# A change to a kernel

A Trainium2 kernel in raw Bass. Each change is traced through the code before it is run; then its result is given, and at the end why.

## The inputs

From the reference program:

~~~python
D_MODEL = 2048
BATCH = 1
SEQ = 256
DEPTH = 1
MIX_WIDTH = D_MODEL
MLA_WIDTH = D_MODEL // 2
HGRN_WIDTH = MIX_WIDTH - MLA_WIDTH
MLA_HEADS = 8
MLA_V_DIM = MLA_WIDTH // MLA_HEADS
MLA_NOPE_DIM = 128
MLA_ROPE_DIM = 64
MLA_Q_RANK = D_MODEL // 4
MLA_KV_RANK = D_MODEL // 8
ROPE_BASE = 10000.0
Q_BLOCK = 128
HGRN_HEADS = 8
HGRN_KEY_DIM = 128
HGRN_VAL_DIM = HGRN_WIDTH // HGRN_HEADS
HGRN_QK_WIDTH = HGRN_HEADS * HGRN_KEY_DIM
HGRN_CHUNK = 64
D_FF = 4 * D_MODEL
NORM_EPS = 1e-6
N_MOD = 6
IN_WIDTH = MLA_Q_RANK + MLA_KV_RANK + MLA_ROPE_DIM + 3 * HGRN_QK_WIDTH + 2 * HGRN_WIDTH
GRID_W = 64
WIN_R = 8
WIN_C = 16
ATTN_HEADS = 8
HEAD_DIM = 128
D_ATTN = ATTN_HEADS * HEAD_DIM
D_CONV = D_MODEL // 2
CONV_WIDTH = 31
CONV_PAD = CONV_WIDTH // 2
D_FF_2 = -(-8 * D_MODEL // (3 * 256)) * 256
EPS = 1e-6
IN_SPLITS = [D_ATTN, D_ATTN, D_ATTN, D_CONV, D_CONV, D_MODEL, D_MODEL]
N_IN = sum(IN_SPLITS)
_drawn_inputs = setup_inputs
def setup_inputs(seed=0):
    out = dict(first_inputs(seed))
    for name, value in second_inputs(seed + 1).items():
        if name != "x":
            out[name + "_2"] = value
    return out
def setup_inputs(seed=0):
    import zlib
    import numpy as np
    out = dict(_drawn_inputs(seed))
    spreads = {}
    factors = {'post_mix_g': 2.77,
     'pre_mlp_g': 2.831,
     'post_mlp_g': 2.819,
     'q_norm_g': 8.0,
     'kv_norm_g': 5.683,
     'hgrn_norm_g': 12.739,
     'hgrn_lb_logits_fwd': 3.093,
     'hgrn_lb_logits_bwd': 3.414,
     'rpb_2': 2.677,
     'conv_ln_b_2': 3.74,
     'b_dw_2': 2.782}
    for name, (base, spread) in spreads.items():
        noise = np.random.default_rng([zlib.crc32(name.encode()), seed]).standard_normal(out[name].shape)
        drawn = base * np.exp(spread * noise) if base else spread * noise
        out[name] = __import__('jax').numpy.asarray(drawn.astype(out[name].dtype))
    for name, factor in factors.items():
        out[name] = (out[name] * factor).astype(out[name].dtype)
    return out
~~~

## The kernel

This version passes the check below. Parts that the changes do not touch are left out, as marked.

~~~python
from contextlib import ExitStack
import numpy as np
import concourse.bass as bass
from concourse import mybir
F32 = mybir.dt.float32
F32R = mybir.dt.float32r
I32 = mybir.dt.int32
U8 = mybir.dt.uint8
ALU = mybir.AluOpType
ACT = mybir.ActivationFunctionType
AX = mybir.AxisListType
P = 128
T = 256
D = 2048
DT = D // P
HEADS = 8
KT = 4
CW = 256
NK = 2
NW = 512
SLOTS = 4
MW = 1024
# ... lines 23 to 28 left out
EPS = 1e-6
# ... lines 30 to 40 left out
ROUND_TAPS = 10, 4, 17
# ... lines 42 to 59 left out
    half = ROPE // 2
# ... lines 61 to 84 left out
    def __init__(self, w, act, row_tile=0, row_tiles=DT, col0=0, width=CW, tiles=(0, P), out=None,
                 kind="plain", step=CW, tmp=None):
        self.w, self.act, self.row_tile, self.row_tiles = w, act, row_tile, row_tiles
        self.col0, self.width, self.tiles, self.out, self.kind = col0, width, tiles, out, kind
        self.step, self.tmp = step, tmp
        self.by_token = kind.startswith("tokens")
        depth = NK if self.by_token else KT
        self.chunks = [(k, min(depth, row_tiles - k)) for k in range(0, row_tiles, depth)]
class Phase:
    def __init__(self, name, iters, body, side=(), outer=False):
        self.name, self.iters, self.body, self.side = name, iters, body, list(side)
        self.chunks = [(b, k0, kn) for b, (lin, _, _) in enumerate(body) for k0, kn in lin.chunks]
        if outer:
            self.chunks.sort(key=lambda c: c[1])
        self.n_chunks = len(self.chunks)
        self.n_panels = len(body)
        self.slot_uses = [sum(j % SLOTS == s for j in range(self.n_chunks)) for s in range(SLOTS)]
# ... lines 102 to 105 left out
    for ph in phases:
        ph.piece0 = pieces
        assert ph.iters == 1 or len(ph.side) % MOD_SLOTS == 0
        pieces += len(ph.side) * ph.iters
def plan(phases, uses):
    chunks, uses, panels, extras, halves = 0, list(uses), 0, 0, 0
    last = [None] * SLOTS
    for ph in phases:
        ph.chunk0, ph.use0, ph.panel0, ph.extra0, ph.half0 = chunks, list(uses), panels, extras, halves
        ph.last_before = list(last)
        for s in range(SLOTS):
            uses[s] += ph.slot_uses[s] * ph.iters
        ph.n_extra = sum(EXTRA[lin.kind] for lin, _, _ in ph.body)
# ... lines 119 to 126 left out
def build(nc, d, out):
    ctx = ExitStack()
    with ctx:
        at = [-(-nc.sbuf_base // 32) * 32]
        SBUF_END = nc.sbuf_usable_end
        def place(name, shape, dt, offset=None):
            size = int(np.prod(shape[1:])) * {F32: 4, F32R: 4, I32: 4, U8: 1}[dt]
            size = -(-size // 32) * 32
            if offset is None:
                offset = at[0]
                at[0] += size
            assert offset + size <= SBUF_END, (name, offset, size)
            return nc.alloc_sbuf_tensor_at(name, shape, dt, offset=offset)
# ... lines 140 to 147 left out
        x_tok = place("x_tok", [P, 2, D], F32)
# ... lines 149 to 160 left out
        lb = place("lb", [P, 4, HEADS], F32)
        ring = place("ring", [P, 4, T], F32)
        rstd = place("rstd", [P, T], F32)
# ... lines 164 to 176 stand in the diff
        ident = consts[:, C_IDENT:C_IDENT + P]
        v_rows = place("v_rows", [P, V_TILES, P], F32, big + 2 * D * 4)
        masks_i = place("masks_i", [P, 2 * len(LEVELS) * P // 2], I32, big + (2 * D + V_TILES * P) * 4)
        xh_0 = place("xh_0", [P, 2, D], F32, big + 24 * size_tile)
        x_turned = place("x_turned", [P, DT, T], F32, big + 48 * size_tile)
        mod_acc_2 = place("mod_acc_2", [P, 2, MW], F32, big + 48 * size_tile)
        mod_acc = place("mod_acc", [P, 2, MW], F32, big + 64 * size_tile)
        mod_w = place("mod_w", [P, MOD_SLOTS, MW], F32, big + 72 * size_tile)
        scale_row = mod_acc[0:1, 1, 0:NW]
# ... lines 186 to 235 left out
        y_4 = place("y_4", [P, 2, D], F32, acts_at)
        row_4 = place("row_4", [P, D], F32, big + 2 * (D_FF2 // P) * size_tile)
# ... lines 238 to 253 left out
        w_or = lin(d["w_out"][0], acts[:, HEADS:], row_tile=HEADS, row_tiles=HEADS, width=NW, step=NW,
                   kind="tokens_add")
# ... lines 256 to 265 left out
        out_2 = lin(d["w_out_2"][0], acts, width=NW, step=NW, kind="tokens")
# ... lines 267 to 295 left out
        by_name = {ph.name: ph for ph in phases}
# ... lines 297 to 301 left out
        summed = sem("summed")
# ... lines 303 to 306 left out
        side_products = sem("side_products")
        mod_mm = sem("mod_mm")
        mods_done = sem("mods_done")
# ... lines 310 to 313 left out
        def freed(ph, it, j, first):
            if j >= SLOTS:
                return chunk_seq(ph, it, j - SLOTS) + 1
            if first:
# ... lines 318 to 323 stand in the diff
            return ph.piece0 + it * len(ph.side) + n
        def pieces_at(ph, j):
            return [(n, *piece) for n, (at_chunk, *piece) in enumerate(ph.side) if at_chunk == j]
        def side_all(name):
            ph = by_name[name]
            return ph.piece0 + len(ph.side) * ph.iters
# ... lines 330 to 342 left out
        def summed_all(name):
            ph = by_name[name]
            return ph.panel0 + ph.n_panels * ph.iters
# ... lines 346 to 352 left out
        class Count:
            def __init__(self, sem_, base=0):
                self.sem, self.base = sem_, base
# ... lines 356 to 360 left out
        def count(name, steps):
            if name not in shared:
                shared[name] = [sem(name), 0]
            c = Count(*shared[name])
            shared[name][1] += steps
            return c
        class Split:
            def __init__(self, src, tiles, dst):
                self.src, self.tiles, self.dst = src, tiles, dst
                self.hi = count("split_hi", tiles // 2)
                self.lo = count("split_lo", tiles // 2)
        class Attention:
            def __init__(self, v, v_tok, prob, prob_t, dst, scale, bias=None, lag=1):
                self.dst = dst
                self.lag = lag
                self.v, self.v_tok, self.prob, self.prob_t = v, v_tok, prob, prob_t
                self.scale, self.bias = scale, bias
                self.v_turned = count("att_v_turned", UNITS)
                self.v_moved = count("att_v_moved", 4)
                self.scores = count("att_scores", UNITS)
                self.biased = count("att_biased", UNITS if bias is not None else 0)
                self.maxed = count("att_maxed", 2 * UNITS)
                self.exped = count("att_exped", UNITS)
                self.inverted = count("att_inverted", UNITS)
                self.normed = count("att_normed", UNITS)
                self.turned = count("att_turned", UNITS)
                self.moved = count("att_moved", UNITS)
                self.out = count("att_out", HEADS)
# ... lines 389 to 396 stand in the diff
                self.first_half = count("first_half", 1)
                self.half_added = count("y_half_added", 1 if partial else 0)
                self.squared = count("y_squared", 8)
# ... lines 400 to 409 stand in the diff
                self.ring = count("h_ring", DT if shift else 0)
                self.hi = count("h_high", DT)
                self.lo = count("h_low", DT)
        row_3_landed, row_4_landed = sem("row_3_landed"), sem("row_4_landed")
        t_1 = Turn(xh_0, gains, (mods, 0), x_turned, 1)
        att1 = Attention(kv1[:, :, 1, :], v1_tok, prob1, prob1_t, att_out, MLA_SCALE, lag=2)
        o_1 = Tokens(y_1, row_1, gate_col, True)
        t_2 = Turn(xh_1, gains, (mods, 3 * DT))
        o_2 = Tokens(y_2, row_2, gate_col, True)
        t_3 = Turn(y_2, column("mix_pre_g_2", 0, DT))
        att2 = Attention(None, v2_tok, prob2, prob2_t, heads_2, NA_SCALE, bias, lag=2)
        s_conv = Split(zc, HEADS, acts[:, HEADS:2 * HEADS])
# ... lines 422 to 430 stand in the diff
            sem, ("const_set", "cols_turned", "cols_moved", "x_parked"))
        x_loads = sem("x_loads")
# ... lines 433 to 455 left out
        def _(sp):
            sp.dma_start(consts[:, :], d["consts"]).then_inc(loads, 16)
            for dst, src in vector_loads(d, v_rows, early=True):
                sp.dma_start(dst, src).then_inc(loads, 16)
# ... lines 460 to 474 left out
            def chunk(ph, it, j, first):
# ... lines 476 to 480 left out
                row = (lin_.row_tile + k0) * P
                panel = p0 + it * stride
                src = lin_.w[row:row + kn * P, bass.ds(panel * lin_.step + lin_.col0, lin_.width)]
                slot = j % SLOTS
                to = wide[0][:, slot, 0:kn, 0:lin_.width] if lin_.by_token else w_raw[:, slot, 0:kn, 0:lin_.width]
# ... lines 486 to 518 left out
            for g in range(8):
                half, quarter = divmod(g, 4)
                cut = slice(quarter * NW, (quarter + 1) * NW)
# ... lines 522 to 525 left out
        def _(pool):
            pool.dma_start(masks_i[:, :], d["masks"]).then_inc(late_loads, 16)
            for dst, src in vector_loads(d, v_rows, early=False):
                pool.dma_start(dst, src).then_inc(late_loads, 16)
            pool.dma_start(pos_i[ROPE:P, :],
                           d["positions"][0:1, :].to_broadcast([ROPE, T])).then_inc(pos_landed, 16)
            pool.wait_ge(summed, summed_all("down_1"))
            pool.wait_ge(*t_3.turned(DT))
            for r in range(GRID_ROWS):
                for i in range(GRID_ROWS):
                    src = bass.AP(d["rpb_2"].tensor,
# ... lines 537 to 540 left out
                    pool.wait_ge(chunk_used, chunk_seq(by_name["in_c"], pair // 4, 2 * (pair % 4)) + 1)
                    pool.dma_start(bias[rows, r // 2, :, i, :], src).then_inc(bias_landed, 16)
            pool.wait_ge(ln_norm, 2 * HEADS)
            pool.dma_start(row_3[:, :], d["mix_post_g_2"][0:1, :].to_broadcast([P, D])).then_inc(row_3_landed, 16)
            pool.wait_ge(extra, extra_all("gate_up"))
            pool.dma_start(row_4[:, :], d["ffn_post_g_2"][0:1, :].to_broadcast([P, D])).then_inc(row_4_landed, 16)
        @block.tensor
        def _(pe):
            def panel(ph, it, b, first):
                lin_ = ph.body[b][0]
                seq, pair = panel_seq(ph, it, b), bank_pair(ph, b)
                if not (first and ph.panel0 + b < 2):
                    pe.wait_ge(summed, seq - 1)
                ids = chunk_ids(ph, b)
                for j in ids:
# ... lines 556 to 565 stand in the diff
                            lo = w_lo[:, slot, k, c:c + P]
                            bank = 2 * pair + n
                            pe.matmul(ps[:, bank, :], hi, lin_.act[:, kk, :, :], start=at_first,
                                      stop=False, skip_group_check=True)
                            mm = pe.matmul(ps[:, bank, 0:T], lo, lin_.act[:, kk, 0, :], start=False,
# ... lines 571 to 573 left out
            def token_chunk(ph, j, halves=(0, 1)):
# ... lines 575 to 577 left out
                if halves[0] == 0:
# ... lines 579 to 676 left out
            def beside(ph, j, first):
# ... lines 678 to 680 left out
                if ph.name == "in_f":
                    if j < 5:
                        rotate(j)
                    if j == 9:
                        pe.wait_ge(rot_done, 15)
                        pe.wait_ge(summed, summed_all("ukv"))
# ... lines 687 to 691 left out
                    if j in (31, 32):
                        pe.wait_ge(*att1.lo(HEADS))
                        pe.wait_ge(side_products, ph.piece0 + 17)
                        sum_mods(mod_acc_2, [j - 31], 5)
                    if j == 47:
                        pe.wait_ge(side_products, side_all("in_f"))
                        sum_mods(mod_acc, [0, 1])
                if ph.name in ("in_hg", "w_oa"):
                    hgrn_step(j if ph.name == "in_hg" else by_name["in_hg"].n_chunks + j)
                if ph.name == "w_or" and j == 3:
# ... lines 702 to 711 stand in the diff
                if ph.name == "down_0" and j == 10:
                    pe.wait_ge(gate_ready, 2)
                    spread_row(o_2)
                if ph.name == "in_v2" and j % 2 == 1 and j < 13:
                    bias_step((j + 3) // 2)
                if ph.name == "in_g" and j == 8:
                    pe.wait_ge(summed, summed_all("in_v2"))
                if ph.name == "in_g" and j % 3 == 2 and (j + 1) // 3 < ATT_STEPS:
                    attention_step(att2, scores_2, (j + 1) // 3)
                if ph.name in turns and first and j < 2:
                    turn(turns[ph.name], range(4 * j + 8, 4 * j + 12))
# ... lines 723 to 732 left out
            def sum_mods(acc, groups, bank=4):
                for g in groups:
                    for i in range(8):
                        mm = pe.matmul(ps[:, bank, 8 * g + i:8 * g + i + 1], acc[:, g, i * P:(i + 1) * P],
                                       ones[:, 0:1], start=True, stop=True)
                    mm.then_inc(mod_mm, 1)
# ... lines 739 to 863 left out
            def level_step(step):
# ... lines 865 to 868 left out
                kk, qq = ((kf, hq), (kb, qb))[way]
# ... lines 870 to 876 left out
            def off_diagonal():
                pe.wait_ge(level_selected, N_STEPS)
                pe.wait_ge(level_updated, 3 * N_STEPS)
                for way in range(2):
                    kk, qq = ((kf, hq), (kb, qb))[way]
                    for h in range(HEADS):
                        s, t = (0, P) if way == 0 else (P, 0)
                        pe.matmul(ps[:, 4 + 2 * way + h // 4, (h % 4) * P:(h % 4 + 1) * P],
                                  kk[:, h, s:s + P], qq[:, h, t:t + P], start=True, stop=True).then_inc(off_mm, 1)
# ... lines 886 to 901 left out
            def spread_heads():
                pe.wait_ge(*ho_stat(3))
                pe.wait_ge(ho_moved, 4)
                for h in range(HEADS):
                    mm = pe.matmul(ps[:, 4 + h // 2, (h % 2) * T:(h % 2 + 1) * T],
                                   consts[0:HEADS, C_IDENT + h:C_IDENT + h + 1].to_broadcast([HEADS, P]),
                                   rstd_h, start=True, stop=True)
# ... lines 909 to 917 stand in the diff
            def before_in_v2():
                pe.wait_ge(bias_landed, 16 * GRID_ROWS ** 2)
# ... lines 920 to 951 left out
        def _(act):
# ... lines 953 to 987 left out
            def token_squares(ph, b):
# ... lines 989 to 991 left out
                if kind in ("tokens_raw", "tokens_part"):
                    cut = slice(p0 * lin_.step, p0 * lin_.step + lin_.width)
                    o = lin_.out[:, :, cut] if kind == "tokens_raw" else by_tokens[ph.name].y[:, :, cut]
                    if seq:
                        act.wait_ge(summed, seq)
                    act.copy(o, ps[:, bank:bank + 2, 0:lin_.width]).then_inc(summed, 1)
                    if ph.name == "in_s" and b < 2:
                        act.wait_ge(summed, seq + 1)
# ... lines 1000 to 1004 left out
                if kind == "tokens_add":
                    act.wait_ge(summed, panel_seq(ph, 0, b) + 1)
                for half in range(2):
                    if b or half:
                        act.wait_ge(*o.squared(2 * b + half))
                    if kind == "tokens":
                        if half == 1:
                            act.wait_ge(*o.weighed(b + 1))
# ... lines 1013 to 1020 stand in the diff
                    if b or half:
                        act.wait_ge(lat_squared, 2 * b + half)
                    act.activation(square[:, 0:rank], tok[:, half, 0:rank], ACT.Square,
                                   accum_out=lat_root[:, b, half:half + 1]).then_inc(lat_squared, 1)
# ... lines 1025 to 1027 left out
            def latent_scale():
                act.wait_ge(lat_stat, 4)
                for b, (tok, rank) in enumerate(((q_tok, Q_RANK), (kv_tok, KV_RANK))):
                    for half in range(2):
                        act.activation(tok[:, half, 0:rank], tok[:, half, 0:rank], ACT.Identity,
                                       scale=lat_root[:, b, half:half + 1]).then_inc(lat_scaled, 1)
            def latent_high():
                act.wait_ge(lat_turned, 1)
                for k in LATENT_ORDER:
                    src = ps[:, k % 4, k // 4 * T:(k // 4 + 1) * T]
                    if k == 6:
                        act.copy(kr[ROPE:P, :], src[ROPE:P]).then_inc(kr_moved, 1)
                    else:
                        act.activation(lat[:, k, 0, :], src, ACT.Identity, scale=latent_gain(k)).then_inc(lat_hi, 1)
            def keep_row(o):
                for i in range(4):
                    act.wait_ge(*o.row_mm(1))
                    act.copy(o.row[:, i * NW:(i + 1) * NW], ps[:, 4 + i, :]).then_inc(o.row_moved.sem, 1)
            def pieces():
                for i in range(8):
                    quarter, half = divmod(i, 2)
                    yield i, half, slice(quarter * NW, (quarter + 1) * NW)
            def turn_norm(t):
                for i, half, cut in pieces():
                    if i:
                        act.wait_ge(*t.squared(i))
                    act.activation(square, x_tok[:, half, cut], ACT.Square,
                                   accum_out=x_sums[:, half, i // 2:i // 2 + 1]).then_inc(t.squared.sem, 1)
                root(x_root[:, :], t.stat)
                act.wait_ge(*t.stat(3))
                for i, half, cut in sorted(pieces(), key=lambda p: p[1]):
                    act.activation(t.xh[:, half, cut], x_tok[:, half, cut], ACT.Identity,
                                   scale=x_root[:, half:half + 1]).then_inc(t.scaled.sem, 1)
# ... lines 1061 to 1066 stand in the diff
                    else:
                        act.wait_ge(*o.half_added(1))
                    src = o.y[:, half, b * NW:(b + 1) * NW]
                else:
                    if half:
                        act.wait_ge(chunk_used, chunk_seq(ph, 0, ph.n_chunks - 1) + 1)
                    else:
                        act.wait_ge(*o.first_half(1))
# ... lines 1075 to 1090 stand in the diff
            def turn_high(t, tiles):
                for k in tiles:
                    if t.shift is not None:
                        act.wait_ge(*t.ring(k + 1))
                        act.copy(acts[:, k, 0, :], ring[:, k % 4, :]).then_inc(t.hi.sem, 1)
                    else:
                        act.wait_ge(*t.turned((k | 1) + 1))
                        act.activation(acts[:, k, 0, :], ps[:, 4 + k // 2 % 4, k % 2 * T:(k % 2 + 1) * T], ACT.Identity,
                                       scale=t.gain[:, k:k + 1]).then_inc(t.hi.sem, 1)
            def root(ap, stat, half=0):
                act.wait_ge(*stat(3 * half + 1))
                act.activation(ap, ap, ACT.Sqrt).then_inc(stat.sem, 1)
            def split_tiles(s, first, end):
                for k in range(first, end, 2):
                    act.copy(s.dst[:, k:k + 2, 0, :], s.src[:, k:k + 2, :]).then_inc(s.hi.sem, 1)
# ... lines 1106 to 1110 left out
            def attention_step(a, u):
                if u < UNITS:
# ... lines 1113 to 1115 left out
                    src = ps[:, 4 + u % 2, 0:T] if a.bias is None else a.prob[:, u % 2, :]
                    act.activation(a.prob[:, u % 2, :], src, ACT.Exp, bias=small[:, u, 1:2],
                                   scale=a.scale if a.bias is None else 1.0,
                                   accum_out=small[:, u, 2:3]).then_inc(a.exped.sem, 1)
# ... lines 1120 to 1231 left out
            def hgrn_step(g):
# ... lines 1233 to 1237 left out
                if g == 22:
# ... lines 1239 to 1242 left out
                    act.wait_ge(summed, summed_all("in_hg"))
                    act.activation(hb[:, :, :], hg[:, :, :], ACT.Sigmoid).then_inc(hg_sig, 1)
                if g == 24:
                    flat = qb[:].rearrange("p h t -> p (h t)")
                    squared = kf[:].rearrange("p h t -> p (h t)")
                    for i in range(4):
                        cut = slice(i * 512, (i + 1) * 512)
                        act.wait_ge(ho_mm, 2 * i + 2)
                        act.copy(flat[:, cut], ps[:, 4 + i, :]).then_inc(ho_moved, 1)
                        act.wait_ge(ho_moved, i + 1)
                        act.activation(squared[:, cut], flat[:, cut], ACT.Square).then_inc(ho_sq, 1)
                if g == 26:
                    root(rstd_h, ho_stat)
                if g == 29:
                    for i in range(2):
                        heads = slice(4 * i, 4 * i + 4)
                        act.wait_ge(h_out, 2 * i + 2)
                        act.copy(acts[:, HEADS + 4 * i:HEADS + 4 * i + 4, 0, :], qb[:, heads, :]).then_inc(h_hi, 1)
# ... lines 1261 to 1285 stand in the diff
                for half in range(2):
                    square_last(o, ph, half)
                    root(y_root[:, half:half + 1], o.stat, half)
            def gate_z():
                act.wait_ge(summed, summed_all("in_c"))
                act.activation(cb[:, 0:4, :], cb[:, 0:4, :], ACT.Sigmoid).then_inc(cb_sig, 1)
            def before_att_o():
                act.wait_ge(summed, summed_all("in_g"))
# ... lines 1294 to 1298 left out
            boundaries = {"up_0": (o_1, t_2), "in_c": (o_2, t_3), "gate_up": (o_3, t_4)}
# ... lines 1300 to 1307 left out
        def _(dve):
            count = [0]
            def link(ins):
                ins.then_inc(dve_chain, 1)
                count[0] += 1
                dve.wait_ge(dve_chain, count[0])
            def remainder(ph, it, j):
# ... lines 1315 to 1317 left out
                cut = (slice(None), slot, slice(0, kn), slice(0, lin_.width))
                raw, high, low = wide if lin_.by_token else (w_raw, w_hi, w_lo)
                dve.tensor_tensor(low[cut], raw[cut], high[cut].bitcast(F32), ALU.subtract).then_inc(lo_ready, 1)
# ... lines 1321 to 1325 left out
            def beside(ph, it, j, first):
# ... lines 1327 to 1331 left out
                if ph.name == "in_f":
# ... lines 1333 to 1336 left out
                    if j == 36:
                        take_mods(2, 4, 5)
                        gate_gain("post_mix_g", 2)
# ... lines 1340 to 1348 stand in the diff
                if ph.name in ("in_hg", "w_oa"):
                    hgrn_step(j if ph.name == "in_hg" else by_name["in_hg"].n_chunks + j)
                if ph.name == "in_v2" and j % 2 == 1:
# ... lines 1352 to 1360 left out
                if ph.name in ("in_qk", "in_v2", "in_g"):
                    round_ = ("in_qk", "in_v2", "in_g").index(ph.name)
                    taps, before = ROUND_TAPS[round_], sum(ROUND_TAPS[:round_])
# ... lines 1364 to 1368 left out
            def modulation(ph, it, first, n, section, r, i):
# ... lines 1370 to 1376 left out
                else:
                    dve.wait_ge(side_products, piece_seq(ph, it, n) - 1)
                    ins = dve.scalar_tensor_tensor(acc, mod_w[:, slot, :], c, acc, ALU.mult, ALU.add)
                ins.then_inc(side_products, 1)
            def convolution(tile, n, done):
                tap = (PAD, *range(PAD), *range(PAD + 1, TAPS))[n]
                shift = tap - PAD
                to, end = max(0, -shift), min(T, T - shift)
# ... lines 1385 to 1390 left out
                else:
                    dve.wait_ge(conv_step, done)
                    ins = dve.scalar_tensor_tensor(o, z_, w, o, ALU.mult, ALU.add)
                ins.then_inc(conv_step, 1)
            def evict(ph, it, b, first):
# ... lines 1396 to 1418 left out
                elif lin_.kind == "gated_add":
# ... lines 1420 to 1422 left out
                    dve.tensor_tensor(o, o, tmp, ALU.add).then_inc(extra, 1)
# ... lines 1424 to 1437 left out
            def token_evict(ph, b):
# ... lines 1439 to 1444 left out
                cut, bank = slice(b * NW, (b + 1) * NW), 2 * bank_pair(ph, b)
                dve.wait_ge(chunk_used, chunk_seq(ph, 0, chunk_ids(ph, b)[-1]) + 1)
                if kind == "tokens_add":
                    dve.tensor_tensor(o.y[:, :, cut], o.y[:, :, cut], ps[:, bank:bank + 2, :],
# ... lines 1449 to 1454 stand in the diff
                    dve.tensor_tensor(o.y[:, 1, cut], ps[:, bank + 1, :], o.row[:, cut],
                                      ALU.mult).then_inc(o.weighed.sem, 1)
# ... lines 1457 to 1462 stand in the diff
                    dve.wait_ge(*o.row_ready)
                dve.wait_ge(*o.squared(2 * b + 2))
# ... lines 1465 to 1474 stand in the diff
                dve.tensor_scalar(ap[:, half:half + 1], ap[:, half:half + 1], 1.0 / D, EPS, ALU.mult,
                                  ALU.add).then_inc(stat.sem, 1)
            def half_inverse(ap, stat, half):
                dve.wait_ge(*stat(3 * half + 2))
                dve.reciprocal(ap[:, half:half + 1], ap[:, half:half + 1]).then_inc(stat.sem, 1)
                dve.wait_ge(*stat(3 * half + 3))
            def add_last(o, ph, half):
                b = ph.n_panels - 1
                if o.partial:
# ... lines 1484 to 1487 left out
                    y = o.y[:, half, b * NW:(b + 1) * NW]
                    ins = dve.tensor_tensor(y, y, ps[:, 2 * bank_pair(ph, b) + half, :], ALU.add)
                    ins.then_inc(*((summed, 1) if half else (o.half_added.sem, 1)))
            def weigh_last(o, ph, half):
                b = ph.n_panels - 1
# ... lines 1493 to 1518 stand in the diff
                        tile, c0 = t.shift
                        if k >= 4:
                            dve.wait_ge(*t.lo(k - 3))
                        dve.wait_ge(*t.turned((k | 1) + 1))
                        src = ps[:, 4 + k // 2 % 4, k % 2 * T:(k % 2 + 1) * T]
                        dve.tensor_scalar(ring[:, k % 4, :], src, t.gain[:, k:k + 1],
                                          tile[:, c0 + k:c0 + k + 1], ALU.mult, ALU.add).then_inc(t.ring.sem, 1)
                    if k >= 2:
                        n = k - 2
                        dve.wait_ge(*t.hi(n + 1 if t.shift else (n | 1) + 1))
                        hi = acts[:, n, 0, :].bitcast(F32)
                        if t.shift is not None:
                            ins = dve.tensor_tensor(acts[:, n, 1, :], ring[:, n % 4, :], hi, ALU.subtract)
                        else:
                            src = ps[:, 4 + n // 2 % 4, n % 2 * T:(n % 2 + 1) * T]
                            ins = dve.scalar_tensor_tensor(acts[:, n, 1, :], src,
                                                           t.gain[:, n:n + 1], hi, ALU.mult, ALU.subtract)
                        ins.then_inc(t.lo.sem, 1)
                dve.wait_ge(*t.lo(DT))
# ... lines 1538 to 1571 stand in the diff
                    dve.wait_ge(*o.squared(7 + half))
                    half_root(y_sums, y_root, o.stat, half)
                    weigh_last(o, ph, half)
                    half_inverse(y_root, o.stat, half)
                    residual(o, ph, o.y, half)
            def invert_root(ap, stat):
                dve.wait_ge(*stat(2))
                dve.reciprocal(ap, ap).then_inc(stat.sem, 1)
                dve.wait_ge(*stat(3))
            def latent_norm():
                dve.wait_ge(lat_squared, 4)
                for b, rank in enumerate((Q_RANK, KV_RANK)):
                    dve.tensor_scalar(lat_root[:, b, :], lat_root[:, b, :], 1.0 / rank, EPS, ALU.mult,
                                      ALU.add).then_inc(lat_stat, 1)
# ... lines 1586 to 1594 left out
            def scale_gain(name, scale):
                link(dve.scalar_tensor_tensor(gains[:, :], mods[:, scale * DT:(scale + 1) * DT], 1.0,
                                              column(name, 0, DT), ALU.add, ALU.mult))
# ... lines 1598 to 1605 left out
            def attention_step(a, u):
                if u < UNITS:
                    dve.wait_ge(*a.scores(u + 1))
                    src = ps[:, 4 + u % 2, 0:T]
                    if a.bias is not None:
# ... lines 1611 to 1618 left out
                        src = a.prob[:, u % 2, :]
# ... lines 1620 to 1671 left out
            def take_mods(groups, before, bank=4):
                dve.wait_ge(mod_mm, before + groups)
                at_ = 8 * before
                dve.tensor_tensor(mods[:, at_:at_ + 8 * groups], ps[:, bank, 0:8 * groups],
                                  column("b_mod", at_, 8 * groups), ALU.add).then_inc(mods_done, groups)
                dve.wait_ge(mods_done, before + groups)
# ... lines 1678 to 1700 left out
            def shift_piece(block, p):
# ... lines 1702 to 1707 left out
                for k in range(2):
# ... lines 1709 to 1711 left out
                    else:
                        dve.wait_ge(shift_used, 2 * n + k)
                        ins = dve.scalar_tensor_tensor(acc, w, c, acc, ALU.mult, ALU.add)
# ... lines 1715 to 1912 left out
    before = None
    for ph, after in zip(phases, [*phases[1:], None]):
        last = len(ph.body) - 1
# ... lines 1916 to 1919 left out
        before = (ph, ph.iters - 1, last, ph.iters == 1)
# ... lines 1921 to 1924 left out
        src = d[name].rearrange("a (r p) -> (a r) p", p=P) if name != "w_dw_2" else \
# ... lines 1926 to 1954 left out
~~~

## The check

Each version is built for the chip and then run in the instruction-level simulator with its race detector on. The run must end, and the outputs must be finite and agree with the reference within bounds. A version can fail by a data race, a semaphore race, a deadlock, NaN or inf, wrong values, a read of memory that it has not written, or a refusal by the build. The simulator fills memory that was never written with NaN and refuses most reads of bytes that still belong to an earlier tile. The race detector takes semaphore waits and drains, with what follows from them, as order. Queue order serves between TensorE's matmuls and transposes, except in the row-tile case below; on another engine it does not order a compute instruction's write after an earlier compute instruction's read, whatever the distance. It also counts as data races, when nothing orders them, two engines on one PSUM bank and 32-partition quadrant, reads included; two matmuls from different row tiles of one tiling mode into one bank and quadrant; and two Pool instructions in which different Q7 cores both read or both write the same 16 partitions, the cores being counted from each operand's start partition. A wait on an engine's compute instruction covers its earlier compute instructions. Most reads of SBUF or PSUM bytes last written under another tensor's name are refused, padding included.

## Change 1, to the kernel above

~~~diff
--- before.py
+++ after.py
@@ -164,13 +164,15 @@
         rstd_h = rstd[0:HEADS, :]
         small = place("small", [P, 16, 4], F32)
         spare = place("spare", [P, 2], F32)
-        y_last = ring[:, 2:4, :].rearrange("p k t -> p (k t)")
         square = ring[:, 0:2, :].rearrange("p k t -> p (k t)")
         gate_col = place("gate_col", [P, DT], F32)
         lat_root = place("lat_root", [P, 2, 2], F32)
         y_sums = place("y_sums", [P, 2, D // NW], F32)
         x_sums = place("x_sums", [P, 2, D // NW], F32)
         y_root = place("y_root", [P, 2], F32)
+        mean_x = place("mean_x", [P, 2], F32)
+        parts = place("parts", [P, 2, 2, D // NW], F32)
+        whole = place("whole", [P, 2, 2], F32)
         x_root = place("x_root", [P, 2], F32)
         size_tile = T * 4
         ps = ctx.enter_context(nc.psum_tensor("ps", [P, 8, 512], F32))
@@ -318,6 +320,7 @@
                 before = ph.last_before[j % SLOTS]
                 return None if before is None else before + 1
             return chunk_seq(ph, it - 1, max(i for i in range(ph.n_chunks) if i % SLOTS == j % SLOTS)) + 1
+        IDLE_BANK = 2 * ((by_name["w_or"].panel0 + 2) % 2)
         def panel_seq(ph, it, b):
             return ph.panel0 + it * ph.n_panels + b
         def piece_seq(ph, it, n):
@@ -389,8 +392,8 @@
                 self.hi = count("att_hi", HEADS)
                 self.lo = count("att_lo", HEADS)
         class Tokens:
-            def __init__(self, y, row, gain=None, partial=False, row_landed=None):
-                self.y, self.row, self.gain, self.partial = y, row, gain, partial
+            def __init__(self, y, row, gain=None, partial=False, row_landed=None, stream=True):
+                self.y, self.row, self.gain, self.partial, self.stream = y, row, gain, partial, stream
                 self.row_mm = count("row_mm", 1 if row_landed is None else 0)
                 self.row_moved = count("row_moved", 4 if row_landed is None else 0)
                 self.row_ready = self.row_moved(4) if row_landed is None else (row_landed, 16)
@@ -400,10 +403,12 @@
                 self.weighed = count("y_weighed", 5 if partial else 4)
                 self.stat = count("y_stat", 6)
                 self.added = count("x_added", 8)
+                self.crossed = count("y_crossed", 8 if stream else 0)
+                self.power = count("w_squared", 8 if stream else 0)
         class Turn:
             def __init__(self, xh, gain, shift=None, parked=None, halves=2):
                 self.xh, self.gain, self.shift, self.parked = xh, gain, shift, parked
-                self.squared = count("x_squared", 8)
+                self.squared = count("x_squared", 8 if halves == 1 else 0)
                 self.stat = count("x_stat", 3 * halves)
                 self.scaled = count("xh_scaled", 8)
                 self.turned = count("xh_turned", DT)
@@ -422,9 +427,19 @@
         s_merged = Split(gate2, DT, acts)
         o_3 = Tokens(y_3, row_3, row_landed=row_3_landed)
         t_4 = Turn(y_3, column("ffn_pre_g_2", 0, DT))
-        o_4 = Tokens(y_4, row_4, row_landed=row_4_landed)
+        o_4 = Tokens(y_4, row_4, row_landed=row_4_landed, stream=False)
         last_of = {"w_or": o_1, "down_1": o_2, "out_2": o_3, "down_2": o_4}
         by_tokens = {"w_oa": o_1, "w_or": o_1, "down_0": o_2, "down_1": o_2, "out_2": o_3, "down_2": o_4}
+        ADDED = (0, 0), (0, 1), (1, 0), (1, 1), (0, 2), (1, 2), (0, 3), (1, 3)
+        def y_last(o, half):
+            return o.row[:, half * NW:(half + 1) * NW]
+        def weighed_at(o, b, half):
+            ph = by_name["out_2"]
+            if b < D // NW - 1:
+                return (summed, panel_seq(ph, 0, b) + 1) if half == 0 else o.weighed(b + 1)
+            return o.weighed(4) if half == 0 else (summed, summed_all("out_2"))
+        def added_at(o, half, quarter):
+            return o.added(ADDED.index((half, quarter)) + 1 if o.stream else 4 * half + quarter + 1)
         dve_chain = sem("dve_chain")
         loads = sem("loads")
         const_set, cols_turned, cols_moved, x_parked = map(
@@ -556,10 +571,12 @@
                     _, k0, kn = ph.chunks[j]
                     slot = j % SLOTS
                     pe.wait_ge(lo_ready, chunk_seq(ph, it, j) + 1)
-                    if first and b == 0 and ph.name in ready:
+                    if first and b == 0 and ph.name in ready and ph.name not in turns:
                         pe.wait_ge(*ready[ph.name](k0 + kn))
                     for k in range(kn):
                         kk = k0 + k
+                        if first and b == 0 and ph.name in turns:
+                            pe.wait_ge(*ready[ph.name](kk + 1))
                         at_first, at_last = j == ids[0] and k == 0, j == ids[-1] and k == kn - 1
                         for n, c in enumerate(lin_.tiles):
                             hi = w_hi[:, slot, k, c:c + P]
@@ -702,10 +719,6 @@
                     pe.wait_ge(gate_ready, 1)
                     pe.wait_ge(h_out, 2)
                     spread_row(o_1)
-                if ph.name == "w_or" and j in (10, 11):
-                    pe.wait_ge(side_products, side_all("w_or"))
-                    pe.wait_ge(*o_1.row_moved(4))
-                    sum_mods(mod_acc, [j - 10])
                 if ph.name == "down_0" and j in (1, 2):
                     pe.wait_ge(side_products, side_all("up_0"))
                     sum_mods(mod_acc, [j - 1])
@@ -909,9 +922,12 @@
                     if h % 4 == 3:
                         mm.then_inc(ho_sum, 1)
             def before_up_0():
-                pe.wait_ge(mods_done, 10)
+                pe.wait_ge(side_products, side_all("w_or"))
+                pe.wait_ge(summed, summed_all("w_or") - 1)
+                sum_mods(mod_acc, [0, 1], IDLE_BANK)
                 turn_first(t_2)
                 turn(t_2, range(8))
+                pe.wait_ge(mods_done, 10)
             def before_in_c():
                 turn_first(t_3)
                 turn(t_3, range(8))
@@ -1013,8 +1029,30 @@
                         src = ps[:, 2 * bank_pair(ph, b) + half, :]
                     else:
                         src = o.y[:, half, b * NW:(b + 1) * NW]
+                    if o.stream and b >= 2 and half == 0 and o.partial:
+                        act.wait_ge(*o.power(2 * (b - 1)))
+                    if o.stream and b >= 1 and not o.partial:
+                        act.wait_ge(*o.power(2 * (b - 1) + half))
                     act.activation(square, src, ACT.Square,
                                    accum_out=y_sums[:, half, b:b + 1]).then_inc(o.squared.sem, 1)
+                    if o.stream and b and not o.partial:
+                        weighed_square(o, b - 1, half)
+                if o.stream and b and o.partial:
+                    weighed_square(o, b - 1, 0)
+                    weighed_square(o, b - 1, 1)
+            def weighed_square(o, b, half, after=None):
+                last = b == D // NW - 1
+                act.wait_ge(*o.squared(after if after is not None else 2 * b + 4 if o.partial else 2 * b + 3 + half))
+                if 2 * b + half:
+                    act.wait_ge(*o.power(2 * b + half))
+                if o.partial:
+                    act.wait_ge(*o.weighed(4 + half if last else b + 1))
+                    src = y_last(o, half) if last else o.y[:, half, b * NW:(b + 1) * NW]
+                else:
+                    act.wait_ge(*weighed_at(o, b, half))
+                    src = o.y[:, half, b * NW:(b + 1) * NW]
+                act.activation(square, src, ACT.Square, scale=D ** -0.5,
+                               accum_out=parts[:, half, 1, b:b + 1]).then_inc(o.power.sem, 1)
             def latent_squares(b):
                 tok, rank = ((q_tok, Q_RANK), (kv_tok, KV_RANK))[b]
                 for half in range(2):
@@ -1061,6 +1099,8 @@
             def square_last(o, ph, half):
                 b = ph.n_panels - 1
                 act.wait_ge(*o.squared(2 * b + half))
+                if o.stream:
+                    act.wait_ge(*o.power(7 if half else 5 if o.partial else 4))
                 if o.partial:
                     if half:
                         act.wait_ge(summed, panel_seq(ph, 0, b) + 1)
@@ -1075,16 +1115,9 @@
                     src = ps[:, 2 * bank_pair(ph, b) + half, :]
                 act.activation(square, src, ACT.Square,
                                accum_out=y_sums[:, half, b:b + 1]).then_inc(o.squared.sem, 1)
-            def square_stream(o, t, half):
-                for quarter in range(4):
-                    n = 4 * half + quarter
-                    act.wait_ge(*o.added(n + 1))
-                    if quarter:
-                        act.wait_ge(*t.squared(n))
-                    act.activation(square, x_tok[:, half, quarter * NW:(quarter + 1) * NW], ACT.Square,
-                                   accum_out=x_sums[:, half, quarter:quarter + 1]).then_inc(t.squared.sem, 1)
-            def scale_half(t, half, quarter):
+            def scale_half(o, t, half, quarter):
                 act.wait_ge(*t.stat(3 * half + 3))
+                act.wait_ge(*added_at(o, half, quarter))
                 cut = slice(quarter * NW, (quarter + 1) * NW)
                 act.activation(t.xh[:, half, cut], x_tok[:, half, cut], ACT.Identity,
                                scale=x_root[:, half:half + 1]).then_inc(t.scaled.sem, 1)
@@ -1261,25 +1294,27 @@
             def load_root():
                 act.activation(spare[:, 1:2], spare[:, 0:1], ACT.Sqrt)
             def boundary(o, t, before, ph):
+                if o.partial:
+                    weighed_square(o, 2, 0, 6)
                 square_last(o, before, 0)
                 root(y_root[:, 0:1], o.stat, 0)
+                weighed_square(o, 2, 1, 7)
+                weighed_square(o, 3, 0, 7)
+                root(x_root[:, 0:1], t.stat, 0)
+                scale_half(o, t, 0, 0)
+                scale_half(o, t, 0, 1)
+                square_last(o, before, 1)
+                weighed_square(o, 3, 1, 8)
+                root(y_root[:, 1:2], o.stat, 1)
                 round_chunk(ph, 0, 0, True)
-                square_stream(o, t, 0)
-                act.wait_ge(*t.squared(4))
-                square_last(o, before, 1)
-                root(x_root[:, 0:1], t.stat, 0)
-                root(y_root[:, 1:2], o.stat, 1)
-                scale_half(t, 0, 0)
-                scale_half(t, 0, 1)
-                square_stream(o, t, 1)
                 root(x_root[:, 1:2], t.stat, 1)
-                scale_half(t, 1, 0)
-                scale_half(t, 1, 1)
+                scale_half(o, t, 1, 0)
+                scale_half(o, t, 1, 1)
                 turn_high(t, range(4))
                 for quarter in range(1, 4):
                     if quarter > 1:
-                        scale_half(t, 0, quarter)
-                        scale_half(t, 1, quarter)
+                        scale_half(o, t, 0, quarter)
+                        scale_half(o, t, 1, quarter)
                     round_chunk(ph, 0, quarter, True)
                     turn_high(t, range(4 * quarter, 4 * quarter + 4))
             def finish(o, ph):
@@ -1340,9 +1375,6 @@
                     forget_step(j)
                 if ph.name == "in_hg" and j == 0:
                     take_mods(2, 6)
-                if ph.name == "w_or" and j == 15:
-                    take_mods(2, 8)
-                    scale_gain("pre_mlp_g", 4)
                 if ph.name == "down_0" and j == 7:
                     take_mods(2, 10)
                     gate_gain("post_mlp_g", 5)
@@ -1449,6 +1481,8 @@
                                       ALU.add).then_inc(summed, 1)
                     if b:
                         weigh(o, b - 1)
+                        cross(o, b - 1, 0)
+                        cross(o, b - 1, 1)
                 else:
                     if b == 0:
                         dve.wait_ge(*o.row_ready)
@@ -1457,6 +1491,9 @@
                     dve.wait_ge(*o.squared(2 * b + 1))
                     dve.tensor_tensor(o.y[:, 0, cut], ps[:, bank, :], o.row[:, cut],
                                       ALU.mult).then_inc(summed, 1)
+                    if o.stream:
+                        cross(o, b, 0)
+                        cross(o, b, 1)
             def weigh(o, b):
                 cut = slice(b * NW, (b + 1) * NW)
                 if b == 0:
@@ -1465,10 +1502,36 @@
                 dve.tensor_tensor(o.y[:, :, cut], o.y[:, :, cut],
                                   o.row[:, cut].rearrange("p (o n) -> p o n", o=1).to_broadcast([P, 2, NW]),
                                   ALU.mult).then_inc(o.weighed.sem, 1)
+            def cross(o, b, half):
+                last = b == D // NW - 1
+                if o is o_1 and b == 0 and half == 0:
+                    dve.wait_ge(x_loads, 64)
+                if 2 * b + half:
+                    dve.wait_ge(*o.crossed(2 * b + half))
+                if o.partial:
+                    dve.wait_ge(*o.weighed(4 + half if last else b + 1))
+                    w = y_last(o, half) if last else o.y[:, half, b * NW:(b + 1) * NW]
+                else:
+                    dve.wait_ge(*weighed_at(o, b, half))
+                    w = o.y[:, half, b * NW:(b + 1) * NW]
+                dve.scalar_tensor_tensor(o.row[:, min(b, 2) * NW:(min(b, 2) + 1) * NW], w, 2.0 / D, x_tok[:, half, b * NW:(b + 1) * NW], ALU.mult,
+                                         ALU.mult, accum_out=parts[:, half, 0, b:b + 1]).then_inc(o.crossed.sem, 1)
+            def stream_root(o, t, half):
+                r = y_root[:, half:half + 1]
+                dve.wait_ge(*o.crossed(7 + half))
+                dve.wait_ge(*o.power(7 + half))
+                link(dve.tensor_reduce(whole[:, half, :], parts[:, half, :, :], AX.X, ALU.add))
+                link(dve.tensor_scalar(whole[:, half, 1:2], whole[:, half, 1:2], r, whole[:, half, 0:1],
+                                       ALU.mult, ALU.add))
+                link(dve.tensor_scalar(mean_x[:, half:half + 1], whole[:, half, 1:2], r, mean_x[:, half:half + 1],
+                                       ALU.mult, ALU.add))
+                dve.tensor_scalar(x_root[:, half:half + 1], mean_x[:, half:half + 1], 0.0, EPS, ALU.max,
+                                  ALU.add).then_inc(t.stat.sem, 1)
             def inverse_root(sums, ap, stat, squared):
                 dve.wait_ge(*squared(8))
-                link(dve.tensor_reduce(ap, sums[:, :, :], AX.X, ALU.add))
-                dve.tensor_scalar(ap, ap, 1.0 / D, EPS, ALU.mult, ALU.add).then_inc(stat.sem, 1)
+                link(dve.tensor_reduce(mean_x[:, :], sums[:, :, :], AX.X, ALU.add))
+                link(dve.tensor_scalar(mean_x[:, :], mean_x[:, :], 1.0 / D, None, ALU.mult))
+                dve.tensor_scalar(ap, mean_x[:, :], EPS, None, ALU.add).then_inc(stat.sem, 1)
                 invert_root(ap, stat)
             def half_root(sums, ap, stat, half):
                 link(dve.tensor_reduce(ap[:, half:half + 1], sums[:, half, :], AX.X, ALU.add))
@@ -1493,26 +1556,28 @@
                 y, row = o.y[:, half, b * NW:(b + 1) * NW], o.row[:, b * NW:(b + 1) * NW]
                 if o.partial:
                     if half:
-                        dve.wait_ge(*o.added(4))
                         dve.wait_ge(summed, panel_seq(ph, 0, b) + 1)
                     else:
                         dve.wait_ge(*o.half_added(1))
-                    dve.tensor_tensor(y_last, y, row, ALU.mult).then_inc(o.weighed.sem, 1)
+                    dve.tensor_tensor(y_last(o, half), y, row, ALU.mult).then_inc(o.weighed.sem, 1)
                 else:
                     ins = dve.tensor_tensor(y, ps[:, 2 * bank_pair(ph, b) + half, :], row, ALU.mult)
                     ins.then_inc(*((summed, 1) if half else (o.weighed.sem, 1)))
-            def residual(o, ph, to, half):
+            def residual(o, ph, to, half, quarters=range(4)):
                 if o.partial or not half:
                     dve.wait_ge(*o.weighed(4 + half))
                 else:
                     dve.wait_ge(summed, summed_all(ph.name))
-                for quarter in range(4):
+                for quarter in quarters:
                     cut = slice(quarter * NW, (quarter + 1) * NW)
-                    y = y_last if o.partial and quarter == 3 else o.y[:, half, cut]
+                    y = y_last(o, half) if o.partial and quarter == 3 else o.y[:, half, cut]
                     dve.scalar_tensor_tensor(to[:, half, cut], y, y_root[:, half:half + 1],
                                              x_tok[:, half, cut], ALU.mult, ALU.add).then_inc(o.added.sem, 1)
-            def turn_low(t, ph):
+            def turn_low(o, t, before, ph):
                 for k in range(DT + 2):
+                    if k in (2, 6):
+                        residual(o, before, x_tok, 0, [2 + k // 4])
+                        residual(o, before, x_tok, 1, [2 + k // 4])
                     if k in (6, 10, 14):
                         remainder(ph, 0, k // 4)
                     if t.shift is not None and k < DT:
@@ -1538,34 +1603,39 @@
             def boundary(o, t, before, ph):
                 if o.partial:
                     weigh(o, 2)
+                    cross(o, 2, 0)
                 add_last(o, before, 0)
                 if o.partial:
                     weigh_last(o, before, 0)
+                    cross(o, 2, 1)
                 dve.wait_ge(*o.squared(7))
                 half_root(y_sums, y_root, o.stat, 0)
                 if not o.partial:
                     weigh_last(o, before, 0)
+                cross(o, 3, 0)
                 half_inverse(y_root, o.stat, 0)
-                if ph.name == "up_0":
-                    dve.wait_ge(x_loads, 64)
-                residual(o, before, x_tok, 0)
+                residual(o, before, x_tok, 0, [0])
+                stream_root(o, t, 0)
+                residual(o, before, x_tok, 0, [1])
+                half_inverse(x_root, t.stat, 0)
                 add_last(o, before, 1)
                 if o.partial:
                     weigh_last(o, before, 1)
-                dve.wait_ge(*t.squared(4))
-                half_root(x_sums, x_root, t.stat, 0)
                 dve.wait_ge(*o.squared(8))
                 half_root(y_sums, y_root, o.stat, 1)
-                half_inverse(x_root, t.stat, 0)
                 if not o.partial:
                     weigh_last(o, before, 1)
+                cross(o, 3, 1)
                 half_inverse(y_root, o.stat, 1)
-                residual(o, before, x_tok, 1)
+                stream_root(o, t, 1)
+                residual(o, before, x_tok, 1, [0])
+                half_inverse(x_root, t.stat, 1)
+                residual(o, before, x_tok, 1, [1])
+                if ph.name == "up_0":
+                    take_mods(2, 8, IDLE_BANK)
+                    scale_gain("pre_mlp_g", 4)
                 remainder(ph, 0, 0)
-                dve.wait_ge(*t.squared(8))
-                half_root(x_sums, x_root, t.stat, 1)
-                half_inverse(x_root, t.stat, 1)
-                turn_low(t, ph)
+                turn_low(o, t, before, ph)
             def finish(o, ph):
                 for half in range(2):
                     add_last(o, ph, half)
~~~

### Trace

1. Hunks in order.
- `y_last` leaves `ring[:, 2:4]`; `mean_x`, `parts`, `whole` are added (8 + 64 + 16 bytes, padded to 32 each).
- `IDLE_BANK`: one PSUM bank of the pair of `w_or` panel 2.
- `Tokens` gets `stream`; semaphores `y_crossed` and `w_squared` take 8 steps per streaming object; `Turn.squared` shrinks to t_1.
- `o_4` gets `stream=False`; `ADDED`, `y_last()` (in `o.row`), `weighed_at` and `added_at` are new.
- TensorE: `ready` waited per tile in `turns` phases; the `w_or` modulation sum moves to `before_up_0`.
- ScalarE: `weighed_square` in `token_squares`, `square_last` and `boundary`; `square_stream` is removed; `scale_half` waits `added_at`.
- VectorE: `take_mods(2, 8)` moves to the boundary; `cross` and `stream_root` are new; `inverse_root` fills `mean_x`; `residual` is split by quarter, the last two quarters inside `turn_low`.

2. The algebra. Is the streamed mean right? `cross` accumulates (2/D)·w·x in `parts[:, half, 0, b]`; the power path squares w·D^-0.5 in `parts[:, half, 1, b]`. `stream_root` forms (power·r + cross)·r + mean_x, which is the mean of (x + r·w)². `mean_x` is first written by `inverse_root`, through `link`, for t_1. Every link is waited, so the formula closes.

3. Scratch of `cross`. It writes `o.row` segment min(b, 2). At b=0 segment 0 is dead after `weighed(1)`, which is waited; at b=2 segment 2 after `weighed(3)`; b=3 reuses segment 2. `y_last(o, 0)` and `y_last(o, 1)` take segments 0 and 1. `cross(o, 2, 0)` waits `crossed(4)`, so the earlier writers of both have finished before `weigh_last`. Segment 3 is never overwritten by scratch.

4. `IDLE_BANK`. Panel 2 of `w_or` and panel 0 of `up_0` have equal parity. TensorE waits `summed_all("w_or") - 1`, so panel 2 has been added out of PSUM. Does `up_0` panel 0 overwrite the sums too early? `pe.wait_ge(mods_done, 10)` ends `before_up_0`, and `take_mods(2, 8, IDLE_BANK)` raises it from 8 to 10 with the read itself. VectorE reaches it needing only `mod_mm` 10, which TensorE issues before its turns, so there is no cycle there.

5. Early use of `x_tok`: `cross` on o_1 waits `x_loads` 64 at its first call. The guards of those loads are left out, so nothing is concluded from them.

6. Quarter order. VectorE issues residuals (0,0), (0,1), (1,0), (1,1), then at k=2 (0,2), (1,2), and at k=6 (0,3), (1,3). `ADDED` lists the same order. ScalarE asks for quarter 2 after `turn_high(4..7)`, whose `ring` values come at k=4..7, after k=2; quarter 3 follows k=6. No cycle shows for a shifted turn.

7. Counts of `power`, partial objects (o_1, o_2). `token_squares` runs for b=0, 1, 2; the last panel belongs to `square_last`, since `y_squared` has 8 steps and `square_last(…, 0)` waits `squared(6)`. After b=1 and b=2 it issues `weighed_square` for panels 0 and 1: 4 increments. The boundary issues (2,0): its own wait is `power(4)`, giving 5. `square_last(0)` waits `power(5)`. Then (2,1) waits 5, giving 6; (3,0) waits 6, giving 7; `square_last(1)` waits 7; (3,1) waits 7, giving 8. `stream_root` waits `crossed(7 + half)` and `power(7 + half)`. All met.

8. VectorE side for a partial object: `cross` for panels 0 and 1 from `token_evict` gives 4, then (2,0), (2,1), (3,0), (3,1) give 8, each waiting its predecessor. Complete.

9. Counts of `power`, o_3 (`partial=False`, `stream=True` by default). `boundaries` has `"gate_up": (o_3, t_4)`, so this path is taken. In `token_squares`, `if o.stream and b and not o.partial: weighed_square(o, b - 1, half)` at b=1 gives (0,0), (0,1), and at b=2 gives (1,0), (1,1): 4 increments. Could b=3 run there as well? That would make `y_squared` 10 against its 8 steps, so no.

10. The boundary for o_3. `if o.partial: weighed_square(o, 2, 0, 6)` is skipped. `square_last(0)` waits `power(4)`, met. `root(y_root[:, 0:1], …)` follows. Next is `weighed_square(o, 2, 1, 7)`, with `if 2 * b + half: act.wait_ge(*o.power(2 * b + half))`, that is `power(5)`. Who makes the fifth increment? Only `weighed_square` increments `o.power.sem`, only ScalarE runs it, and (2,0) is issued nowhere for a non-partial object. The boundary body stands whole in the diff.

11. Could the shared count hide the gap? `count` gives bases 0, 8 and 16 for o_1, o_2 and o_3, and o_4 adds 0. The first two objects issue exactly 8 each, so the semaphore stands at 16 + 4 = 20 while the wait needs 21. The increments that follow are behind the wait on ScalarE's own queue. The wait can never be met.

12. What stops with it. VectorE performs `cross(o, 3, 0)`, since its own count reaches 6 from `token_evict` and then 7. `half_inverse` and residual (0,0) pass. `stream_root(o, t, 0)` then waits `power(7)`, which is never reached. TensorE in the `gate_up` preamble needs scaled halves that ScalarE has not written. No engine can release ScalarE.

13. Remaining places. `square` is shared by both kinds of square; every write waits the previous `squared` and `power` counts on the paths of step 7. DVE writes `ring[:, 0]` in `turn_low` only after `power(8)` in `stream_root(…, 1)`. `y_2` doubles as t_3's `xh`: `scale_half` waits the residual of that quarter, and `t.stat` comes after `power`, so ScalarE's own earlier reads are covered. Nothing here fails before step 10.

14. Forecast: the first two boundaries are expected to run; at the third, ScalarE should block on an increment that nothing issues, on every schedule. A missing square of panel 2, half 0 would also spoil the mean, but the wait is met first. The expected failure is a deadlock.

Verdict before the run: it deadlocks (chance of passing: 4 in 100).

### Result

The version deadlocked.

~~~text
DeadlockException: Deadlock detected!
simulate(): machine quiescent with 43 timeline(s) still parked — deadlock:
  core 0 I-10663: parked on SemWait { wait: SyncWait { sync_type: semaphore, id: 130, ant_name: Some("xh_scaled"), wait_mode: sem_ge_imm, wait_value: Some(25), wait_reg: None }, receive_overhead_ns: 29 }
  core 0 I-148
~~~

## Trying a fix

Steps 10 and 11 found it; step 12 explains the message. `xh_scaled` 25 is the first scaling of `t_4` (base 24), behind ScalarE's blocked `power(5)`. Panel 2, half 0 of `o_3` needs its weighted square, after square 7. The printed message is cut there.

~~~diff
--- before.py
+++ after.py
@@ -1299,4 +1299,6 @@
                 square_last(o, before, 0)
                 root(y_root[:, 0:1], o.stat, 0)
+                if not o.partial:
+                    weighed_square(o, 2, 0, 7)
                 weighed_square(o, 2, 1, 7)
                 weighed_square(o, 3, 0, 7)
~~~

The new call waits `squared(7)`, `power(4)` and the sum of panel 2, all supplied earlier, so (2,0), (2,1), (3,0) and (3,1) bring `power` to 5, 6, 7 and 8 and every part is filled. Partial objects keep their order. `t_3` already ran an unshifted turn. The risk is a fault in the `gate_up` boundary or later, such as an overlay in left-out lines around `row_3`, never reached before. Chance of passing: 87 in 100.

The patched version passed the check.

The run bears out the missing increment: all outputs agreed in the simulator, while the patched version was not run on a chip. It cures the fault, supplying both the count and the square term, and gives up nothing of the change. "after square 7" is the patch's choice, not a need: the call could precede `square_last`, waiting `squared(6)`, if `square_last` then waited `power(5)`. The feared later fault did not appear.

## Why change 1 failed

The deciding rule comes from the code: a wait above every count that can be reached never ends. The Trainium skill's page on debugging hangs lists unsatisfiable semaphore waits as a cause of hangs, so a chip would hang too (not run).

Before the change no such count existed. `square_stream` waited on `o.added`, which VectorE's `residual` raised for partial and non-partial objects alike.

The trace in hindsight. Steps 10 and 11 decided it and hold.

Step 3 is false for `o_3`: "after `weighed(1)`, which is waited". At b=0, for half 0, `weighed_at` returns `(summed, panel_seq(ph, 0, b) + 1)`. The buffer is still safe, since the half 1 product is issued earlier on VectorE and that wait covers it.

Step 4 is false in "needing only `mod_mm` 10": VectorE first passes two `stream_root` calls and four `half_inverse` calls, which wait on ScalarE.

Step 1 is false in listing `square_last` among the places of `weighed_square`: `square_last` only gains a wait on `o.power`, and the calls stand in `token_squares` and `boundary`.

Step 9 infers the unprinted panel 3 branch from the 8 steps of `y_squared`, and step 5 leaves the guards of the `x_tok` loads open. The patched version's passing run settles both doubts in the simulator.

To carry over. When a chain of squares sharing one counting semaphore is split between a panel loop and a boundary, list every (panel, half) increment for each kind of object, compare each wait on the raising engine's own queue with the count issued before it there, and check that each wait on another engine asks for a count that can be reached.
